# A change to a kernel

A Trainium2 kernel in Tile. Each change is traced through the code before it is run; then its result is given, and at the end why.

## The inputs

From the reference program:

~~~python
D_MODEL = 1024
BATCH = 1
SEQ = 512
DEPTH = 1
ROPE_THETA = 500000.0
NORM_EPS = 1e-6
BLOCK_Q = 128
MLA_HEADS = 8
MLA_NOPE_DIM = 64
MLA_ROPE_DIM = 32
MLA_QK_DIM = MLA_NOPE_DIM + MLA_ROPE_DIM
MLA_V_DIM = 64
MLA_Q_RANK = 384
MLA_KV_RANK = 256
MLA_WIDTH = MLA_HEADS * MLA_V_DIM
DIFF_HEADS = 4
DIFF_HEAD_DIM = 64
DIFF_V_DIM = 2 * DIFF_HEAD_DIM
DIFF_ROT_DIM = DIFF_HEAD_DIM // 4
DIFF_QK_WIDTH = DIFF_HEADS * 2 * DIFF_HEAD_DIM
DIFF_WIDTH = DIFF_HEADS * DIFF_V_DIM
N_BRANCHES = 2
IN_SIZES = (MLA_Q_RANK, MLA_KV_RANK, MLA_ROPE_DIM, DIFF_QK_WIDTH, DIFF_QK_WIDTH, DIFF_WIDTH, N_BRANCHES * D_MODEL)
IN_WIDTH = MLA_Q_RANK + MLA_KV_RANK + MLA_ROPE_DIM + 2 * DIFF_QK_WIDTH + DIFF_WIDTH + N_BRANCHES * D_MODEL
FFN_HIDDEN = ((-(-8 * D_MODEL // 3) + 255) // 256) * 256
CHUNK = 64
Q_BLOCK = 128
HEAD_DIM = 64
FOX_HEADS = 8
DSA_HEADS = 8
IDX_HEADS = 8
IDX_DIM = 32
TOPK_MAX = 256
ROPE_FRACTION = 4
D_FF = 2816
N_SUBLAYERS = 3
FOX_WIDTH = FOX_HEADS * HEAD_DIM
def setup_inputs(seed=0):
    out = dict(first_inputs(seed))
    for name, value in second_inputs(seed + 1).items():
        if name != "x":
            out[name + "_2"] = value
    return out
def setup_inputs(seed=0):
    import zlib
    import numpy as np
    out = dict(_drawn_inputs(seed))
    spreads = {}
    factors = {'norm_mix_g': 3.104,
     'b_gate': 3.25,
     'mla_q_norm_g': 8.0,
     'mla_kv_norm_g': 8.0,
     'diff_lambda_k1': 8.0,
     'diff_lambda_q2': 8.0,
     'diff_subln_g': 6.659,
     'norm_ffn_g': 4.01,
     'norm_final_g': 2.887,
     'ada_b_2': 3.695,
     'norm_g_2': 4.34,
     'fox_f_bias_2': 64.0,
     'fox_qk_g_2': 8.0,
     'dsa_qk_g_2': 8.0}
    for name, (base, spread) in spreads.items():
        noise = np.random.default_rng([zlib.crc32(name.encode()), seed]).standard_normal(out[name].shape)
        drawn = base * np.exp(spread * noise) if base else spread * noise
        out[name] = jnp.asarray(drawn.astype(out[name].dtype))
    for name, factor in factors.items():
        out[name] = (out[name] * factor).astype(out[name].dtype)
    return out
~~~

## The kernel

This version passes the check below. Parts that the changes do not touch are left out, as marked.

~~~python
import logging
import math
from contextlib import ExitStack
import numpy as np
import concourse.bass as bass
import concourse.tile as tile
from concourse import mybir
from concourse._compat import with_exitstack
F32 = mybir.dt.float32
F32R = mybir.dt.float32r
I32 = mybir.dt.int32
AF = mybir.ActivationFunctionType
OP = mybir.AluOpType
AX = mybir.AxisListType
P = 128
S = 512
NT = S // P
D = 1024
KD = D // P
FF = 2816
KF = FF // P
EPS = 1e-6
BIG = 1.0e30
CHUNK = 64
TOPK = 128
WST, WHL = 3, 3
HEAD, TAIL = 3, 3
LAT1, LAT2 = 1600.0, 3900.0
_VROWS = [("b_gate", 16), ("mla_q_norm_g", 3), ("mla_kv_norm_g", 2),
          ("diff_subln_g", 1), ("norm_ffn_g", 8), ("norm_final_g", 8), ("norm_g_2", 24), ("c_2", 8)]
_VOFF = {}
# ... lines 32 to 35 left out
_VFOX = _o
_VN = _o + 2
# ... lines 38 to 43 left out
C_TRI, C_CAU, C_CHK, C_ONE, C_FR = 0, 128, 640, 768, 896
C_FOX = C_FR + NF1 + NF2
C_SEL = C_FOX + 18
C_N = C_SEL + P
# ... lines 48 to 66 left out
def tile_two_blocks(ctx: ExitStack, tc: tile.TileContext, A: dict, out: bass.AP, dbg=None, stop=None):
    nc = tc.nc
    PE, ACT, DVE, POOL, SP = nc.tensor, nc.scalar, nc.vector, nc.gpsimd, nc.sync
    PSUM = bass.MemoryType.PSUM
    dbg = dbg or {}
    def bc(ap, shape):
        return ap.to_broadcast(shape)
    def flat(name):
        ap = A[name]
        n = 1
        for s in ap.shape:
            n *= s
        return ap.tensor, ap.offset, n
    def rows(name, n0=0, n=None):
        t, o, tot = flat(name)
        n = tot // P if n is None else n
        return bass.AP(tensor=t, offset=o + n0 * P, ap=[[P, n], [1, P]])
    def bcast_rows(name, off, n):
        t, o, _ = flat(name)
        return bass.AP(tensor=t, offset=o + off, ap=[[0, P], [1, n]])
    def dump(name, ap):
        if name in dbg:
            SP.dma_start(dbg[name], ap)
    def mark(n):
        if "marks" in dbg:
            dbg["marks"].append((n, int(nc.get_next_instruction_name().split("-")[1])))
    const = ctx.enter_context(tc.tile_pool(name="const", bufs=1))
    xp = ctx.enter_context(tc.tile_pool(name="xp", bufs=1))
    hp = ctx.enter_context(tc.tile_pool(name="hp", bufs=1))
    wp = ctx.enter_context(tc.tile_pool(name="wp", bufs=1))
    tp = ctx.enter_context(tc.tile_pool(name="tp", bufs=1))
    pp = ctx.enter_context(tc.tile_pool(name="pp", bufs=1, space=PSUM))
    def psd():
        return pp.tile([P, 512], F32, name="psd", tag="d", bufs=4)
    def pst():
        return pp.tile([P, 512], F32, name="pst", tag="tr", bufs=1)
    def pss():
        return pp.tile([P, 512], F32, name="pss", tag="s", bufs=2)
    def pso():
        return pp.tile([P, 512], F32, name="pso", tag="o", bufs=1)
    HALVES = ((0, 256), (256, 512))
    WHOLE = ((0, 512),)
    w_in = A["w_in"][0]
    w_in2 = A["w_in_2"][0]
    ctx.enter_context(tc.manual_schedule(engines={mybir.EngineType.PE}))
    clock = [0.0]
    agenda = []
    def pe(ns):
        clock[0] += ns
        while agenda and agenda[0][0] <= clock[0]:
            agenda.pop(0)[1]()
    def later(ns, f):
        agenda.append((clock[0] + ns, f))
        agenda.sort(key=lambda a: a[0])
    def flush():
        while agenda:
            agenda.pop(0)[1]()
    p0 = ExitStack()
    pre = p0.enter_context(tc.tile_pool(name="pre", bufs=1))
    ident = const.tile([P, P], F32, name="ident")
    SP.dma_start(ident, A["ident"])
    vm = pre.tile([8, P], F32, name="vm")
    ACT.dma_start(vm, rows("norm_mix_g"))
    xN = pre.tile([P, NT, D], F32, name="xN")
# ... lines 131 to 133 left out
    CC = const.tile([P, C_N], F32, name="CC")
    POOL.dma_start(CC, A["consts"])
    dsag = const.tile([P, 2, 64], F32, name="dsag")
    POOL.dma_start(dsag.rearrange("p a b -> p (a b)"), bcast_rows("dsa_qk_g_2", 0, 128))
    foxb = const.tile([P, 8], F32, name="foxb")
# ... lines 139 to 141 left out
    chk = CC[:, C_CHK:C_CHK + P]
    def causal(t):
        return CC[:, C_CAU + 384 - P * t:C_CAU + 512]
    def parts(pool, n, tag, rows_=P, cols_=S):
        return [(pool.tile([rows_, cols_], F32R, name=f"{tag}h{k}", tag=f"{tag}h{k}"),
                 pool.tile([rows_, cols_], F32R, name=f"{tag}l{k}", tag=f"{tag}l{k}")) for k in range(n)]
    mark("setup")
    gm = const.tile([P, 8], F32, name="gm")
    ps = pst()
# ... lines 151 to 167 left out
    def rsqrt_of(v, n):
        nt_ = tp.tile([P, 3, n], F32, name="nt_", tag=f"nt{n}", bufs=2)
        y, u, nv = nt_[:, 0], nt_[:, 1], nt_[:, 2]
        DVE.tensor_scalar(u.bitcast(I32), v.bitcast(I32), 1, None, op0=OP.logical_shift_right)
        DVE.tensor_scalar(y.bitcast(I32), u.bitcast(I32), -1.0, float(0x5f3759df), op0=OP.mult, op1=OP.add)
        DVE.tensor_scalar(nv, v, -0.5, None, op0=OP.mult)
        for _ in range(3):
            DVE.tensor_tensor(u, y, y, op=OP.mult)
            DVE.tensor_tensor(u, u, nv, op=OP.mult)
            DVE.scalar_tensor_tensor(y, u, 1.5, y, op0=OP.add, op1=OP.mult)
        return y
    def rstd_of(ssum, n, width):
        v = tp.tile([P, n], F32, name="v_", tag=f"v{n}", bufs=2)
        DVE.tensor_scalar(v, ssum, 1.0 / width, EPS, op0=OP.mult, op1=OP.add)
        return rsqrt_of(v, n)
    def load_w(W, r0, nk, c0, ncol, eng=None):
        st = wp.tile([P, 1024], F32, name="wst", tag="wst", bufs=WST)
# ... lines 185 to 190 left out
        hi = wp.tile([P, 1024], F32R, name="whi", tag="whi", bufs=WHL)
        lo = wp.tile([P, 1024], F32R, name="wlo", tag="wlo", bufs=WHL)
# ... lines 193 to 196 left out
    def split(kt, m):
        r, k0 = [], 0
        while k0 < kt:
            n = min(m, kt - k0)
            r.append((k0, n))
            k0 += n
        return r
    def col_pieces(W, kt, c0, eng=None):
        n = -(-kt // 8)
        per = -(-kt // n)
        r = []
        for k0, n_ in split(kt, per):
            hi, lo = load_w(W, k0 * P, n_, c0, P, eng)
            r += [(hi[:, k], lo[:, k]) for k in range(n_)]
        return r
    def mm3(ps, a, b, first, last):
        PE.matmul(ps, a[0], b[0], start=first, stop=False)
        PE.matmul(ps, a[0], b[1], start=False, stop=False)
        PE.matmul(ps, a[1], b[0], start=False, stop=last)
    def sl(a, s):
        return a[0][:, s], a[1][:, s]
    def gemm_T(items, acts, kt):
        for W, c0, ev in items:
            ws = col_pieces(W, kt, c0)
            ps = psd()
            for k in range(kt):
                mm3(ps, ws[k], acts[k], k == 0, k == kt - 1)
                if k == kt - 1:
                    ev(ps, 0, S)
                pe(648)
                yield 648
    def gemm_T_halves(items, acts, kt, after=None, k_outer=False):
        ws = [col_pieces(W, kt, c0, POOL if k_outer else None) for W, c0, _ in items]
        for a, b in HALVES:
# ... lines 231 to 246 left out
            if after:
                after(a, b)
    def gemm_N(*a):
        run(gemm_Ng(*a))
    def gemm_Ng(W, c0, ncol, acts, kt, evac):
        pq = [psd() for _ in range(NT)]
        for k0, nk in split(kt, 1024 // ncol):
            hi, lo = load_w(W, k0 * P, nk, c0, ncol)
            for t in range(NT):
                for k in range(nk):
                    mm3(pq[t][:, :ncol], sl(acts[k0 + k], slice(t * P, (t + 1) * P)), (hi[:, k], lo[:, k]),
                        k0 + k == 0, k0 + k == kt - 1)
                    if k0 + k == kt - 1:
                        evac(pq[t][:, :ncol], t)
                    ns = 3 * max(107.0, ncol / 2.4)
                    pe(ns)
                    yield ns
    def run(g):
        for _ in g:
            pass
    def weave(main, fill):
        debt = 0.0
        for want in main:
            debt += want
            while debt > 0:
                n = next(fill, None)
                if n is None:
                    break
                debt -= n
        run(fill)
    def chain(*gs):
        for g in gs:
            if callable(g):
                g()
            else:
                yield from g
    def bcast_tok(r, cols):
        ps = pss()
        for i, c in enumerate(cols):
            PE.transpose(ps[:, i * P:(i + 1) * P], r[:, c:c + 1].to_broadcast([P, P]), ident)
        return ps
    class Stat:
        def __init__(self, name):
            self.acc = tp.tile([P, S], F32, name="acc" + name, tag="acc" + name, bufs=1)
            self.seen = set()
        def add(self, x, a, b, scale=1.0):
            for a, b, o in ([(a, b, 0)] if b - a <= 256 else [(a, a + 256, 0), (a + 256, b, 256)]):
                xx = x[:, o:o + b - a]
                if a not in self.seen:
                    ACT.activation(self.acc[:, a:b], xx, AF.Square, scale=scale)
                    self.seen.add(a)
                else:
                    sq = tp.tile([P, b - a], F32, name="sq", tag="sq", bufs=2)
                    ACT.activation(sq, xx, AF.Square, scale=scale)
                    DVE.tensor_tensor(self.acc[:, a:b], self.acc[:, a:b], sq, op=OP.add)
        def sums(self, a, b, ps, c0):
            for i in range((b - a) // P):
                s = a + i * P
                PE.matmul(ps[:, c0 + i:c0 + i + 1], self.acc[:, s:s + P], ones[:, 0:1],
                          start=True, stop=True)
    def norm_half(x, R, a, b, g, sh, acts):
        for k in range(KD):
            xn = tp.tile([P, b - a], F32, name="xn", tag="xn", bufs=2)
            hi, lo = acts[k]
            DVE.scalar_tensor_tensor(xn, x[k][:, a:b], g(k), R, op0=OP.mult, op1=OP.mult)
            if sh is None:
                ACT.activation(hi[:, a:b], xn, AF.Copy)
                DVE.tensor_tensor(lo[:, a:b], xn, hi[:, a:b].bitcast(F32), op=OP.subtract)
            else:
                ACT.activation(hi[:, a:b], xn, AF.Identity, bias=sh(k))
                DVE.scalar_tensor_tensor(lo[:, a:b], xn, sh(k), hi[:, a:b].bitcast(F32),
                                         op0=OP.add, op1=OP.subtract)
    def norm_T(x, stat, g, sh):
        acts = parts(hp, KD, "h")
        def half(a, b):
            def first():
                pv = pst()
                stat.sums(a, b, pv, 0)
                r = rstd_of(pv[:, 0:2], 2, D)
                later(LAT2, lambda: second(r))
            def second(r):
                R = bcast_tok(r, (0, 1))
                norm_half(x, R[:, :b - a], a, b, g, sh, acts)
            later(LAT1, first)
        return acts, half
    def apply_rope(ap, x, H, o, half, tab):
# ... lines 333 to 337 left out
        tt = [ap.tile([P, 512], F32, name="rp", tag="sc", bufs=3)[:, :n].rearrange(
            "p (t h i) -> p t h i", t=NT, h=H) for _ in range(3)]
        DVE.tensor_tensor(tt[0], x1, cb, op=OP.mult)
        DVE.tensor_tensor(tt[1], x2, sb, op=OP.mult)
        DVE.tensor_tensor(tt[2], x1, sb, op=OP.mult)
        DVE.tensor_tensor(x1, tt[0], tt[1], op=OP.subtract)
        DVE.tensor_tensor(x2, x2, cb, op=OP.mult)
        DVE.tensor_tensor(x2, x2, tt[2], op=OP.add)
    def turn(src, rows_, hi, lo, scale=None, bank=psd):
        ps = bank()
        for t in range(NT):
            PE.transpose(ps[:rows_, t * P:(t + 1) * P], src(t), ident)
        if scale is None:
            ACT.activation(hi, ps[:rows_], AF.Copy)
            DVE.tensor_tensor(lo, ps[:rows_], hi.bitcast(F32), op=OP.subtract)
        else:
            ACT.activation(hi, ps[:rows_], AF.Copy, scale=scale)
            DVE.scalar_tensor_tensor(lo, ps[:rows_], scale, hi.bitcast(F32), op0=OP.mult, op1=OP.subtract)
    def head_parts(pool, src, rows_, nm, scale=None, bank=psd):
        hi = pool.tile([P, S], F32R, name=nm + "h", tag=nm + "h", bufs=2)
        lo = pool.tile([P, S], F32R, name=nm + "l", tag=nm + "l", bufs=2)
        turn(src, rows_, hi[:rows_], lo[:rows_], scale, bank)
        return hi, lo
    def attention(ap, maps, fill):
        n = len(maps) * NT
        qk, st, ex_late, exs = {}, {}, [], {}
        def prep(m):
            if m < len(maps):
                p = maps[m]["prep"]
                qk[m] = p() if p else qk[m - 1]
                if maps[m]["extra"]:
                    ex_late.append((m, maps[m]["extra"]))
        def scores(i):
            m, t = divmod(i, NT)
            M = maps[m]
            q, k = qk[m]
            w = P * (t + 1)
            qs = slice(t * P, (t + 1) * P)
            st[i] = [one_map(M, m, t, q, k, w, qs, *r) for r in zip(M["rows"], M["sums"])]
            if "pair" in M:
                M["pair"](t, *(sc[:, :w] for sc in st[i]))
            st[i] = st[i][0]
        def one_map(M, m, t, q, k, w, qs, rows, sums):
            r0, r1 = rows
            ps = pss()
            PE.matmul(ps[:, :w], q[0][r0:r1, qs], k[0][r0:r1, :w], start=True, stop=False)
# ... lines 384 to 392 left out
            sc = ap.tile([P, S], F32, name="sc", tag="sc", bufs=3)
            mn = ap.tile([P, 1], F32, name="mn", tag="mn", bufs=4)
            DVE.tensor_tensor_reduce(sc[:, :w], ps[:, :w], M["mask"](t), scale=1.0, scalar=3.0e38,
                                     op0=OP.add, op1=OP.min, accum_out=mn)
            ACT.activation(sc[:, :w], sc[:, :w], AF.Exp, bias=mn, scale=-1.0,
                           accum_out=sums[:, t:t + 1])
            return sc
        def turned(i):
            t = i % NT
            w = P * (t + 1)
            pt = pst()
            for j in range(t + 1):
                PE.transpose(pt[:, j * P:(j + 1) * P], st[i][:, j * P:(j + 1) * P], ident)
            pe(107.0 * (t + 1))
            pT = ap.tile([P, S], F32, name="pT", tag="pT", bufs=2)
            (ACT.copy if t % 2 else DVE.tensor_copy)(pT[:, :w], pt[:, :w])
            st[i] = pT
        po = {}
        def values(i):
            m, t = divmod(i, NT)
            M = maps[m]
            if t == 0:
                po[m] = pso()
            pT = st.pop(i)
            for j in range(t + 1):
                PE.matmul(M["po"](po[m], t), pT[:, j * P:(j + 1) * P], M["V"](j), start=j == 0, stop=j == t)
            pe(213.0 * (t + 1))
            if t == NT - 1:
                M["done"](po.pop(m))
        prep(0)
        for i in range(n + 2):
            if i < n:
                scores(i)
            yield fill * 0.5
            if 0 <= i - 1 < n:
                turned(i - 1)
            if i % NT == 1 and i < n:
                prep(i // NT + 1)
            yield fill * 0.25
            if 0 <= i - 2 < n:
                values(i - 2)
            yield fill * 0.25
    MOD = const.tile([P, 72], F32, name="MOD")
    ada = A["ada_w_2"][0]
    ada_state = {"i": 0}
    def ada_group(fp):
# ... lines 439 to 442 left out
        acc = fp.tile([P, 512], F32, name="ada", tag="ada", bufs=2)
        for q in range(4):
            st = wp.tile([P, 1024], F32, name="wst", tag="wst", bufs=WST)
            v = st.rearrange("p (k c) -> p k c", k=2)
            SP.dma_start(v, ada[q * 256:q * 256 + 256, i * 512:i * 512 + 512].rearrange("(k p) c -> p k c", p=P))
            for k in range(2):
                kc = cond[:, 2 * q + k:2 * q + k + 1]
                if q + k == 0:
                    DVE.tensor_scalar(acc, v[:, k], kc, None, op0=OP.mult)
                else:
                    DVE.scalar_tensor_tensor(acc, v[:, k], kc, acc, op0=OP.mult, op1=OP.add)
        v = fp.tile([P, 512], F32, name="ada", tag="ada", bufs=2)
        DVE.transpose(v, acc)
        g = i % 6
        if g == 0:
            ada_state["sums"] = fp.tile([P, 96], F32, name="ada_red", tag="ada_red", bufs=2)
        ada_red = ada_state["sums"]
        DVE.tensor_reduce(ada_red[:, 16 * g:16 * g + 16], v.rearrange("p (c j) -> p c j", j=32), axis=AX.X, op=OP.add)
        def columns():
            s = i // 6
            ps = pso()
            PE.matmul(ps[:, :96], CC[:, C_SEL:C_SEL + P], ada_red, start=True, stop=True)
            for q in range(4):
                r = slice(32 * q, 32 * q + 32)
                DVE.tensor_tensor(MOD[r, 24 * s:24 * s + 24],
                                  ps[r, :96].rearrange("p (c q) -> p c q", q=4)[:, :, q],
                                  VC[r, 128 + 24 * s:128 + 24 * s + 24], op=OP.add)
            mods(s)
        if g == 5:
            later(9000, columns)
    def ffn(x, acts, w1, w3, w2, gate, stat_add, after, tick=None):
        with tc.tile_pool(name="ffn", bufs=1, reuse_waits="tile") as fp:
            hid = parts(fp, KF, "f")
            sil = {}
            def ev_gate(m):
                def ev(ps, a, b):
                    if a == 0:
                        sil[m] = fp.tile([P, S], F32, name="sil", tag="sil", bufs=2)
                    ACT.activation(sil[m][:, a:b], ps, AF.Silu)
                return ev
            def ev_up(m):
                def ev(ps, a, b):
                    hf = fp.tile([P, b - a], F32, name="hf", tag="hf", bufs=2)
                    DVE.tensor_tensor(hf, ps, sil[m][:, a:b], op=OP.mult)
                    hi, lo = hid[m]
                    ACT.activation(hi[:, a:b], hf, AF.Copy)
                    DVE.tensor_tensor(lo[:, a:b], hf, hi[:, a:b].bitcast(F32), op=OP.subtract)
                return ev
# ... lines 491 to 498 left out
            def ev_down(m):
                def ev(ps, a, b):
                    if gate is None:
                        DVE.tensor_tensor(x[m][:, a:b], ps, x[m][:, a:b], op=OP.add)
                    else:
                        DVE.scalar_tensor_tensor(x[m][:, a:b], ps, gate(m), x[m][:, a:b],
                                                 op0=OP.mult, op1=OP.add)
                    stat_add(m, a, b)
                return ev
# ... lines 508 to 510 left out
    s0 = const.tile([P, NT], F32, name="s0")
    for t in range(NT):
        sqj = pre.tile([P, D], F32, name="sqj", tag="sqj", bufs=1)
        ACT.activation(sqj, xN[:, t], AF.Square, accum_out=s0[:, t:t + 1])
    r0 = const.tile([P, NT], F32, name="r0")
    DVE.tensor_copy(r0, rstd_of(s0, NT, D))
    def sumsq_heads(x, H, dim, pool, n=NT):
        ss = tp.tile([P, n * H], F32, name="ss", tag=f"ss{n * H}", bufs=2)
        per = min(n, max(1, 512 // (H * dim)))
        for t in range(0, n, per):
            sq = pool.tile([P, 512], F32, name="sqh", tag="pT", bufs=2)
            v = sq[:, :per * H * dim].rearrange("p (t h d) -> p t h d", t=per, h=H)
            ACT.activation(v, x[:, t:t + per], AF.Square)
            DVE.tensor_reduce(ss[:, t * H:(t + per) * H].rearrange("p (t h) -> p t h", t=per), v,
                              axis=AX.X, op=OP.add)
        return ss
    def gate_items(W, c0, dst, bias, R=None):
        def mk(m):
            def ev(ps, a, b):
                d = dst(m)[:, a:b]
                if R is not None:
                    DVE.tensor_tensor(d, ps, R[:, a:b], op=OP.mult)
                    ACT.activation(d, d, AF.Tanh, scale=0.5, bias=bias(m))
                else:
                    ACT.activation(d, ps, AF.Tanh, scale=0.5)
            return ev
        return [(W, c0 + m * P, mk(m)) for m in range(KD)]
    def merge_first(t2):
        def mk(m):
            def ev(ps, a, b):
                d = t2[m][:, a:b]
                DVE.scalar_tensor_tensor(d, d, 1.0, ps, op0=OP.add, op1=OP.mult)
            return ev
        return mk
    nB = 10
    def merge(ap, t1, t2, mg):
        def mk(m):
            def ev(ps, a, b):
                sm = ap.tile([P, S], F32, name="sm", tag="sc", bufs=3)
                DVE.scalar_tensor_tensor(sm, t1[m], 1.0, ps, op0=OP.add, op1=OP.mult)
                DVE.tensor_tensor(sm, sm, t2[m], op=OP.add)
                hi = ap.tile([P, S], F32R, name="mgh", tag="T2", bufs=8)
                lo = ap.tile([P, S], F32R, name="mgl", tag="B", bufs=nB)
                ACT.activation(hi, sm, AF.Copy)
                DVE.tensor_tensor(lo, sm, hi.bitcast(F32), op=OP.subtract)
                mg.append((hi, lo))
            return ev
# ... lines 558 to 560 left out
    with tc.tile_pool(name="a1", bufs=1, reuse_waits="tile") as ap:
        sums = ap.tile([P, 64], F32, name="sums")
        rs = ap.tile([P, 64], F32, name="rs")
        v1 = ap.tile([P, P], F32, name="v1", tag="T2", bufs=8)
        v2 = ap.tile([P, P], F32, name="v2", tag="T2", bufs=8)
        for n, c in _VROWS:
            POOL.dma_start(v1[_VOFF[n]:_VOFF[n] + c, :], rows(n))
        t_, o_, _ = flat("fox_qk_g_2")
# ... lines 569 to 573 left out
        pi = ap.tile([8, P], I32, name="pi", tag="T2", bufs=8)
        POOL.dma_start(pi[0:4, :], rows("positions"))
        POOL.dma_start(pi[4:8, :], rows("positions_2"))
        lamv = ap.tile([P, 4, 64], F32, name="lamv", tag="T2", bufs=8)
# ... lines 578 to 580 left out
        PJ = ap.tile([P, NT, 1568], F32, name="PJ", tag="PJ")
        def ev_pj(g):
            def ev(ps, t):
                ACT.activation(PJ[:, t, 392 * g:392 * g + 392], ps, AF.Copy, scale=r0[:, t:t + 1])
            return ev
        gemm_N(w_in, o1, 392, h, KD, ev_pj(0))
        mark("tables")
        VC = const.tile([P, 128 + 72 + 8], F32, name="VC")
        ps = pst()
        PE.transpose(ps[:, :_VN], v1[:_VN, :], ident[:_VN, :_VN])
        PE.transpose(ps[:, 128:200], v2[:72, :], ident[:72, :72])
        pf = ap.tile([8, P], F32, name="pf", tag="T2", bufs=8)
# ... lines 593 to 597 left out
        def col(name, k=0):
            o = _VOFF[name] + k
            return VC[:, o:o + 1]
        derived = const.tile([P, 32], F32, name="derived")
# ... lines 602 to 606 left out
        foxgq = derived[:, 17:18]
        DVE.tensor_scalar(foxgq, VC[:, _VFOX:_VFOX + 1], -0.125, None, op0=OP.mult)
        foxgk = VC[:, _VFOX + 1:_VFOX + 2]
        cond = derived[:, 18:26]
        ACT.activation(cond, VC[:, _VOFF["c_2"]:_VOFF["c_2"] + 8], AF.Silu)
        NFA = NF1 + NF2
        rope = const.tile([P, 2, NT, NFA], F32, name="rope")
        ang = ap.tile([P, NT, NFA], F32, name="ang", tag="T2", bufs=8)
# ... lines 615 to 617 left out
        kk = ap.tile([P, NT, NFA], F32, name="kk", tag="T2", bufs=8)
        MAGIC = 12582912.0
        DVE.tensor_scalar(kk, ang, 1.0 / (2.0 * math.pi), MAGIC, op0=OP.mult, op1=OP.add)
        DVE.tensor_scalar(kk, kk, MAGIC, None, op0=OP.subtract)
# ... lines 622 to 631 left out
        def table(o, half):
            return rope[:, 0, :, o:o + half], rope[:, 1, :, o:o + half]
        lam4 = const.tile([P, 4], F32, name="lam4")
        lj = ap.tile([P, 64], F32, name="lj", tag="T2", bufs=8)
# ... lines 636 to 645 left out
        R0 = ap.tile([P, S], F32, name="R0")
        ACT.copy(R0, bcast_tok(r0, range(NT)))
        mark("ropediff")
        krN = ap.tile([P, NT, 1, 32], F32, name="krN")
# ... lines 650 to 657 left out
        B = lambda nm: ap.tile([P, S], F32R, name=nm, tag="B", bufs=nB)
        t2 = [ap.tile([P, S], F32, name=f"t2_{m}", tag="T2", bufs=8) for m in range(KD)]
        oTd = [(xp.tile([P, S], F32R, name=f"odh{k}", tag=f"x{2 * k}"),
                xp.tile([P, S], F32R, name=f"odl{k}", tag=f"x{2 * k + 1}")) for k in range(4)]
        def mk_diff(hh):
            s0_, s1_ = (sums[:, 8 * hh + 4 * i:8 * hh + 4 * i + 4] for i in range(2))
            r0_, r1_ = (rs[:, 8 * hh + 4 * i:8 * hh + 4 * i + 4] for i in range(2))
            def prep():
                q = head_parts(ap, lambda t: dqN[:, t, 2 * hh:2 * hh + 2].rearrange("p h d -> p (h d)"), P, "q", -0.125)
                k = head_parts(ap, lambda t: dkN[:, t, 2 * hh:2 * hh + 2].rearrange("p h d -> p (h d)"), P, "k")
                return q, k
            def pair(t, p0, p1):
                c = slice(t, t + 1)
                DVE.reciprocal(r1_[:, c], s1_[:, c])
                DVE.scalar_tensor_tensor(r1_[:, c], r1_[:, c], nlam, s0_[:, c], op0=OP.mult, op1=OP.mult)
                DVE.scalar_tensor_tensor(p0, p1, r1_[:, c], p0, op0=OP.mult, op1=OP.add)
            def done(po):
                DVE.reciprocal(r0_, s0_)
                o = ap.tile([P, NT, P], F32, name="odN", tag="oN", bufs=2)
                DVE.tensor_tensor(o, po.rearrange("p (t d) -> p t d", t=NT), r0_[:, :, None].to_broadcast([P, NT, P]),
                                  op=OP.mult)
                rd = rstd_of(sumsq_heads(o[:, :, None, :], 1, P, ap), NT, P)
                DVE.tensor_tensor(o, o, rd[:, :, None].to_broadcast([P, NT, P]), op=OP.mult)
                later(7000, lambda: turn(lambda t: o[:, t], P, oTd[hh][0], oTd[hh][1], g08))
            return dict(prep=prep, rows=[(0, 64), (64, 128)], mask=causal,
                        V=lambda j: dvN[:, j, hh], po=lambda p, t: p[:, t * P:(t + 1) * P],
                        sums=[s0_, s1_], extra=None, pair=pair, done=done)
        maps = [mk_diff(hh) for hh in range(4)]
# ... lines 686 to 688 left out
        def lat_items(c0, n, dst, g, stat):
            def mk(m):
                def ev(ps, a, b):
                    hi, lo = dst[m]
                    stat.add(ps, 0, S)
                    ACT.activation(hi, ps, AF.Copy, scale=col(g, m))
                    DVE.scalar_tensor_tensor(lo, ps, col(g, m), hi.bitcast(F32), op0=OP.mult, op1=OP.subtract)
                return ev
            return [(w_in, c0 + m * P, mk(m)) for m in range(n)]
        filler = chain(gemm_T(lat_items(0, 3, qlT, "mla_q_norm_g", sq_), h, KD),
                       gemm_T(lat_items(384, 2, klT, "mla_kv_norm_g", sk_), h, KD),
                       gemm_T(gate_items(w_in, 2208 + 1024, lambda m: t2[m],
                                         lambda m: hb[:, 8 + m:9 + m], R0), h, KD))
# ... lines 702 to 706 left out
        vl = ap.tile([P, 8], F32, name="vl")
        r02 = ap.tile([P, 8], F32, name="r02")
# ... lines 709 to 711 left out
        DVE.tensor_tensor(vl, vl, r02, op=OP.mult)
        DVE.tensor_scalar(vl, vl, EPS, None, op0=OP.add)
        y = rsqrt_of(vl, 8)
        rl = ap.tile([P, 8], F32, name="rl")
# ... lines 716 to 719 left out
        mqk = ap.tile([P, NT, 1536], F32, name="mqk", tag="PJ")
        mqN = mqk[:, :, 0:768].rearrange("p t (h d) -> p t h d", h=8)
        mkN = mqk[:, :, 768:1536].rearrange("p t (h d) -> p t h d", h=8)
        mvN = ap.tile([P, NT, 8, 64], F32, name="mvN")
# ... lines 724 to 727 left out
        def ev_kv(hf):
            def ev(ps, t):
                v = ps.rearrange("p (h d) -> p h d", h=4)
                s = rl[:, 4 + t:5 + t]
                ACT.activation(mkN[:, t, 4 * hf:4 * hf + 4, 0:64], v[:, :, 0:64], AF.Copy, scale=s)
                ACT.activation(mvN[:, t, 4 * hf:4 * hf + 4, :], v[:, :, 64:128], AF.Copy, scale=s)
            return ev
# ... lines 735 to 741 left out
        def t1_of(m):
            while len(t1) <= m:
                t1.append(ap.tile([P, S], F32, name="t1", tag="B", bufs=nB))
            return t1[m]
        oTm = {}
        def pair_done(hh, c, on, oT_at):
            def done(po):
                r = rs[:, c:c + 4]
                DVE.reciprocal(r, sums[:, c:c + 4])
                if hh % 2 == 0:
                    on[hh // 2] = ap.tile([P, NT, 2, 64], F32, name="oN", tag="oN", bufs=2)
                o = on[hh // 2]
                DVE.tensor_tensor(o[:, :, hh % 2], po[:, :256].rearrange("p (t d) -> p t d", t=NT),
                                  r[:, :, None].to_broadcast([P, NT, 64]), op=OP.mult)
                if hh % 2:
                    hi, lo = oT_at(hh // 2)
                    later(2500, lambda: turn(lambda t: o[:, t].rearrange("p h d -> p (h d)"), P, hi, lo))
            return done
        on = {}
        oTm = [(xp.tile([P, S], F32R, name=f"omh{k}", tag=f"x{2 * k}"),
                xp.tile([P, S], F32R, name=f"oml{k}", tag=f"x{2 * k + 1}")) for k in range(4)]
        def mk_mla(hh):
            c = 32 + hh * 4
            def prep():
                q = head_parts(ap, lambda t: mqN[:, t, hh], 96, "q")
                k = head_parts(ap, lambda t: mkN[:, t, hh], 96, "k")
                return q, k
            return dict(prep=prep, rows=[(0, 96)], mask=causal, V=lambda j: mvN[:, j, hh],
                        po=lambda p, t: p[:, t * 64:t * 64 + 64], sums=[sums[:, c:c + 4]], extra=None,
                        done=pair_done(hh, c, on, lambda k: oTm[k]))
        m2 = merge_first(t2)
        brd = [(A["w_branch_diff"][0], m * P, m2(m)) for m in range(KD)]
        filler = chain(gemm_T(brd, oTd, 4), gemm_T(gate_items(w_in, 2208, t1_of, lambda m: hb[:, m:m + 1], R0), h, KD))
        for _ in range(8):
            next(filler)
        weave(attention(ap, [mk_mla(hh) for hh in range(8)], 45.0e3 / 34), filler)
# ... lines 778 to 782 left out
        x = [xp.tile([P, S], F32, name=f"x{k}", tag=f"x{k}") for k in range(KD)]
        mark("out1")
        st = Stat("a")
        def ev_out1(m):
            def ev(ps, a, b):
                DVE.scalar_tensor_tensor(x[m][:, a:b], ps, 0.5, x[m][:, a:b], op0=OP.mult, op1=OP.add)
                st.add(x[m][:, a:b], a, b)
            return ev
        its = [(A["w_out"][0], m * P, ev_out1(m)) for m in range(KD)]
        def xT(k):
            xr = ap.tile([P, NT, P], F32, name="xr", tag="pT", bufs=2)
            SP.dma_start(xr, xsrc[:, :, k * P:(k + 1) * P])
            def f():
                ps = pss()
                for t in range(NT):
                    PE.transpose(ps[:, t * P:(t + 1) * P], xr[:, t], ident)
                ACT.copy(x[k], ps)
            return f
# ... lines 801 to 807 left out
    def both(m, a, b):
        st1.add(x[m][:, a:b], a, b)
        st2.add(x[m][:, a:b], a, b, scale=col("norm_final_g", m))
    GS = const.tile([P, 24], F32, name="GS")
    G5 = const.tile([P, 24], F32, name="G5")
    def gs(s):
        return lambda k: GS[:, 8 * s + k:8 * s + k + 1]
    def shf(s):
        return lambda k: MOD[:, 24 * s + k:24 * s + k + 1]
    def mods(s):
        o = _VOFF["norm_g_2"] + 8 * s
        DVE.scalar_tensor_tensor(GS[:, 8 * s:8 * s + 8], MOD[:, 24 * s + 8:24 * s + 16], 1.0, VC[:, o:o + 8],
                                 op0=OP.add, op1=OP.mult)
        DVE.tensor_scalar(G5[:, 8 * s:8 * s + 8], MOD[:, 24 * s + 16:24 * s + 24], 0.5, None, op0=OP.mult)
    GF = const.tile([P, 8], F32, name="GF")
    def half_final(a, b):
# ... lines 824 to 826 left out
        def first():
# ... lines 828 to 830 left out
            v = tp.tile([P, 4], F32, name="vf", tag="vf", bufs=2)
            q = tp.tile([P, 2], F32, name="qf", tag="qf", bufs=2)
# ... lines 833 to 839 left out
        def second(y, q):
            R2 = bcast_tok(q, (0, 1))
            R1 = bcast_tok(y, (0, 1))
            norm_half(x, R2[:, :b - a], a, b, lambda k: GF[:, k:k + 1], shf(0), half_final.h)
            for k in range(KD):
                DVE.scalar_tensor_tensor(x[k][:, a:b], x[k][:, a:b], col("norm_final_g", k), R1[:, :b - a],
                                         op0=OP.mult, op1=OP.mult)
        later(LAT1, first)
    def tick(every, last):
        def f(i, fp):
            if i % every == 0 and ada_state["i"] < last:
                ada_group(fp)
        return f
    ffn(x, h, A["w_ffn_gate"][0], A["w_ffn_up"][0], A["w_ffn_down"][0], None, both, half_final, tick(6, 6))
    h = half_final.h
    mark("ffn2")
    def one_stat(st):
        return lambda m, a, b: st.add(x[m][:, a:b], a, b)
    st = Stat("a")
    nxt = {}
    def half_mix(a, b):
        if a == 0:
            nxt["h"], nxt["f"] = norm_T(x, st, gs(1), shf(1))
        nxt["f"](a, b)
    ffn(x, h, A["ffn1_w1_2"][0], A["ffn1_w3_2"][0], A["ffn1_w2_2"][0],
        lambda m: G5[:, m:m + 1], one_stat(st), half_mix, tick(3, 18))
    h = nxt["h"]
    nB = 8
    with tc.tile_pool(name="a2", bufs=1, reuse_waits="tile") as ap:
        sums = ap.tile([P, 64], F32, name="sums")
        rs = ap.tile([P, 64], F32, name="rs")
        t2 = [ap.tile([P, S], F32, name=f"t2_{m}", tag="T2", bufs=8) for m in range(KD)]
        gate_a = gate_items(w_in2, 2480, lambda m: t2[m], None)
        gemm_T_halves(gate_a[:HEAD], h, KD, k_outer=True)
        flush()
        mark("small")
        smN = ap.tile([P, NT, 432], F32, name="smN")
        gemm_N(w_in2, ((1536, 8), (2056, 424)), 432, h, KD, lambda ps, t: ACT.copy(smN[:, t], ps))
        mark("logsig")
        ffb = ap.tile([P, NT, 8], F32, name="ffb")
        DVE.tensor_tensor(ffb, smN[:, :, 0:8], foxb[:, None, :].to_broadcast([P, NT, 8]), op=OP.add)
        lg = [ap.tile([P, 32], F32, name=f"lg{i}") for i in range(4)]
        z = ffb.rearrange("p t h -> p (t h)")
        DVE.tensor_scalar(lg[0], z, -1.0, None, op0=OP.mult)
        DVE.tensor_tensor(lg[0], lg[0], z, op=OP.min)
        ACT.activation(lg[0], lg[0], AF.Exp)
        DVE.tensor_scalar(lg[1], lg[0], 1.0, None, op0=OP.add)
        ACT.activation(lg[2], lg[1], AF.Ln)
        DVE.tensor_scalar(lg[3], lg[1], -1.0, None, op0=OP.add)
        DVE.tensor_tensor(lg[3], lg[0], lg[3], op=OP.subtract)
        DVE.reciprocal(lg[1], lg[1])
        DVE.tensor_tensor(lg[3], lg[3], lg[1], op=OP.mult)
        DVE.tensor_tensor(lg[2], lg[2], lg[3], op=OP.add)
        DVE.scalar_tensor_tensor(lg[2], z, 0.0, lg[2], op0=OP.min, op1=OP.subtract)
# ... lines 894 to 900 left out
        DVE.tensor_scalar(iwN, iwN, 8 ** -0.5, None, op0=OP.mult)
        def head_norm(x, H):
            r = rstd_of(sumsq_heads(x, H, 64, ap), NT * H, 64)
            DVE.tensor_tensor(x, x, r.rearrange("p (t h) -> p t h", t=NT)[:, :, :, None].to_broadcast(
                [P, NT, H, 64]), op=OP.mult)
        mark("projfox")
        fqN = ap.tile([P, NT, 8, 64], F32, name="fqN", tag="A0")
        fkN = ap.tile([P, NT, 8, 64], F32, name="fkN", tag="A1")
        fvN = ap.tile([P, NT, 8, 64], F32, name="fvN", tag="A2")
        gemm_N(w_in2, 0, 512, h, KD, lambda ps, t: ACT.copy(fqN[:, t].rearrange("p h d -> p (h d)"), ps))
        head_norm(fqN, 8)
        Fs = ap.tile([P, NT, 32], F32, name="Fs")
        Fr = ap.tile([P, NT, 8], F32R, name="Fr")
        Ff = ap.tile([P, NT, 8], F32, name="Ff")
        FT = ap.tile([32, S], F32, name="FT")
        FM = ap.tile([32, S], F32R, name="FM")
        fc = CC[:32, C_FOX:C_FOX + 18]
        def fsum():
            psF = pso()
            for t in range(NT):
                for u in range(t + 1):
                    PE.matmul(psF[:, 8 * t:8 * t + 8], tri if u == t else ones, lg[2][:, 8 * u:8 * u + 8],
                              start=u == 0, stop=u == t)
            DVE.tensor_copy(Ff, psF[:, :32].rearrange("p (t h) -> p t h", t=NT))
            ACT.activation(Fr, Ff, AF.Copy)
            for i in (0, 2):
                DVE.tensor_copy(Fs[:, :, 8 * i:8 * i + 8], Fr.bitcast(F32))
                DVE.tensor_tensor(Fs[:, :, 8 * i + 8:8 * i + 16], Ff, Fr.bitcast(F32), op=OP.subtract)
            later(4000, frows)
        def frows():
            psx = pso()
            for t in range(NT):
                PE.transpose(psx[:32, t * P:(t + 1) * P], Fs[:, t], ident)
            ACT.copy(FT, psx[:32])
            DVE.tensor_scalar(FM, FT, fc[:, 16:17], fc[:, 17:18], op0=OP.mult, op1=OP.add)
        iq, ik = [], []
        ik4 = ap.tile([P, NT, 4, 32], F32, name="ik4", tag="pT", bufs=2)
        DVE.tensor_copy(ik4, ikN.to_broadcast([P, NT, 4, 32]))
        def turn_iq(k):
            iq.append(head_parts(ap, lambda t: iqN[:, t, 4 * k:4 * k + 4].rearrange("p h d -> p (h d)"), P, "q",
                                 bank=pst))
        def turn_ik():
            ik.extend(head_parts(ap, lambda t: ik4[:, t].rearrange("p h d -> p (h d)"), P, "k", bank=pst))
        later(1000, lambda: turn_iq(0))
        later(4000, lambda: turn_iq(1))
        later(7000, turn_ik)
        later(10000, fsum)
        gemm_N(w_in2, 512, 512, h, KD, lambda ps, t: ACT.copy(fkN[:, t].rearrange("p h d -> p (h d)"), ps))
        head_norm(fkN, 8)
        mark("index")
        bias = [chk] + [ap.tile([P, P * (t + 1)], F32, name=f"wk{t}") for t in range(1, NT)]
        def index():
            for t in range(1, NT):
                w = P * (t + 1)
                qs = slice(t * P, (t + 1) * P)
                wk = bias[t]
                for hh in range(8):
                    rr = slice(32 * (hh % 4), 32 * (hh % 4) + 32)
                    tpos = (32 * (hh % 4), 0)
                    ah, al = iq[hh // 4]
                    ps = pss()
                    PE.matmul(ps[:, :w], ah[rr, qs], ik[0][rr, :w], start=True, stop=False, tile_position=tpos)
                    PE.matmul(ps[:, :w], ah[rr, qs], ik[1][rr, :w], start=False, stop=False, tile_position=tpos)
                    PE.matmul(ps[:, :w], al[rr, qs], ik[0][rr, :w], start=False, stop=True, tile_position=tpos)
                    rl_ = ap.tile([P, S], F32, name="rl_", tag="sc", bufs=3)
                    ACT.activation(rl_[:, :w], ps[:, :w], AF.Relu, scale=32 ** -0.5)
                    if hh == 0:
                        DVE.tensor_scalar(wk, rl_[:, :w], iwN[:, t, 0:1], None, op0=OP.mult)
                    else:
                        DVE.scalar_tensor_tensor(wk, rl_[:, :w], iwN[:, t, hh:hh + 1], wk, op0=OP.mult, op1=OP.add)
                    yield 850
                DVE.tensor_tensor(wk[:, w - P:], wk[:, w - P:], chk, op=OP.subtract)
        weave(index(), gemm_Ng(w_in2, 1024, 512, h, KD,
                               lambda ps, t: ACT.copy(fvN[:, t].rearrange("p h d -> p (h d)"), ps)))
        def keep_round(t, r):
            wk = bias[t]
            m8 = ap.tile([P, 8], F32, name="m8", tag="m8", bufs=2)
            DVE.max(out=m8, in_=wk)
            DVE.match_replace(out=wk, in_to_replace=m8, in_values=wk, imm_value=-3.0e38)
            if r == TOPK // 8 - 1:
                w = P * (t + 1)
                DVE.tensor_scalar(wk, wk, -2.0e38, BIG, op0=OP.is_gt, op1=OP.mult)
                DVE.tensor_tensor(wk[:, w - P:], wk[:, w - P:], chk, op=OP.add)
        rounds = [(t, r) for t in range(1, NT) for r in range(TOPK // 8)]
        mark("attfox")
        on = {}
        B = lambda nm: ap.tile([P, S], F32R, name=nm, tag="B", bufs=nB)
        oTf = [(B("ofh"), B("ofl")) for _ in range(4)]
        def mk_fox(hh):
            def prep():
                g = hh // 2
                q = head_parts(ap, lambda t: fqN[:, t, 2 * g:2 * g + 2].rearrange("p h d -> p (h d)"), P, "q", foxgq)
                k = head_parts(ap, lambda t: fkN[:, t, 2 * g:2 * g + 2].rearrange("p h d -> p (h d)"), P, "k", foxgk)
                return q, k
            def extra():
                fs = ap.tile([32, S], F32R, name="fs", tag="fs", bufs=1)
                DVE.tensor_scalar(fs, FT, fc[:, hh:hh + 1], fc[:, 8 + hh:9 + hh], op0=OP.mult, op1=OP.add)
                return fs, FM
            i = hh % 2
            return dict(prep=prep if i == 0 else None, rows=[(64 * i, 64 * i + 64)], mask=causal,
                        V=lambda j: fvN[:, j, hh], po=lambda p, t: p[:, t * 64:t * 64 + 64],
                        sums=[sums[:, 4 * hh:4 * hh + 4]], extra=extra,
                        done=pair_done(hh, 4 * hh, on, lambda k: oTf[k]))
        filler = chain(gemm_T(gate_a[HEAD:], h, KD))
        weave(attention(ap, [mk_fox(hh) for hh in range(8)], 25.5e3 / 34), filler)
        for t, r in rounds:
            keep_round(t, r)
        mark("projdsa")
        dqN = ap.tile([P, NT, 8, 64], F32, name="dq2N", tag="A0")
        gemm_N(w_in2, 1544, 512, h, KD, lambda ps, t: ACT.copy(dqN[:, t].rearrange("p h d -> p (h d)"), ps))
        head_norm(dkN, 1)
        for t in range(NT):
            DVE.tensor_tensor(dkN[:, t], dkN[:, t], dsag[:, 1:2, :], op=OP.mult)
        apply_rope(ap, dkN, 1, 0, 8, table(NF1, 8))
        head_norm(dqN, 8)
        for t in range(NT):
            DVE.tensor_tensor(dqN[:, t], dqN[:, t], dsag[:, 0:1, :].to_broadcast([P, 8, 64]), op=OP.mult)
        apply_rope(ap, dqN, 8, 0, 8, table(NF1, 8))
        dk2 = ap.tile([P, NT, 2, 64], F32, name="dk2", tag="pT", bufs=2)
        DVE.tensor_copy(dk2, dkN.to_broadcast([P, NT, 2, 64]))
        mark("brfox")
        m2 = merge_first(t2)
        run(gemm_T([(A["w_br_fox_2"][0], m * P, m2(m)) for m in range(KD)], oTf, 4))
        kk_ = head_parts(ap, lambda t: dk2[:, t].rearrange("p h d -> p (h d)"), P, "k")
        mark("attdsa")
        t1 = []
        on = {}
        oTs = [ap.tile([P, 4, S], F32R, name=f"oTs{i}", tag=f"A{i + 1}") for i in range(2)]
        def mk_dsa(hh):
            def prep():
                g = hh // 2
                return head_parts(ap, lambda t: dqN[:, t, 2 * g:2 * g + 2].rearrange("p h d -> p (h d)"), P, "q",
                                  -0.125), kk_
            i = hh % 2
            c = 32 + 4 * hh
            return dict(prep=prep if i == 0 else None, rows=[(64 * i, 64 * i + 64)], mask=lambda t: bias[t],
                        V=lambda j: dvN[:, j], po=lambda p, t: p[:, t * 64:t * 64 + 64],
                        sums=[sums[:, c:c + 4]], extra=None,
                        done=pair_done(hh, c, on, lambda k: (oTs[0][:, k], oTs[1][:, k])))
        filler = chain(gemm_T(gate_items(w_in2, 3504, t1_of, None), h, KD))
        weave(attention(ap, [mk_dsa(hh) for hh in range(8)], 33.0e3 / 34), filler)
        mark("brdsa")
        mg = []
        m1 = merge(ap, t1, t2, mg)
        run(gemm_T([(A["w_br_dsa_2"][0], m * P, m1(m)) for m in range(KD)],
                   [(oTs[0][:, k], oTs[1][:, k]) for k in range(4)], 4))
        mark("out2")
        st = Stat("a")
        def ev_out2(m):
            def ev(ps, a, b):
                DVE.scalar_tensor_tensor(x[m][:, a:b], ps, G5[:, 8 + m:9 + m], x[m][:, a:b], op0=OP.mult, op1=OP.add)
                st.add(x[m][:, a:b], a, b)
            return ev
        its = [(A["w_out_2"][0], m * P, ev_out2(m)) for m in range(KD)]
        run(gemm_T(its[:-TAIL], mg, KD))
        h, half = norm_T(x, st, gs(2), shf(2))
        gemm_T_halves(its[-TAIL:], mg, KD, half)
    mark("ffn3")
    outv = out[0].rearrange("(t p) d -> p t d", p=P)
    def finish(m, a, b):
        later(1500, lambda: finish_(m, a, b))
    def finish_(m, a, b):
        ps = pst()
        ot = tp.tile([P, S], F32, name="ot", tag="accb", bufs=1)
        n = (b - a) // P
        for i in range(n):
            PE.transpose(ps[:, i * P:(i + 1) * P], x[m][:, a + i * P:a + (i + 1) * P], ident)
        ACT.copy(ot[:, :b - a], ps[:, :b - a])
        SP.dma_start(outv[:, a // P:b // P, m * P:(m + 1) * P], ot[:, :b - a].rearrange("p (t d) -> p t d", t=n))
    ffn(x, h, A["ffn2_w1_2"][0], A["ffn2_w3_2"][0], A["ffn2_w2_2"][0], lambda m: G5[:, 16 + m:17 + m], finish, None)
    flush()
_OUT = ((1, S, D), "float32")
def kernel(**inputs):
# ... lines 1074 to 1077 left out
    try:
# ... lines 1079 to 1083 left out
        for name, a in feeds.items():
            arrays[f"in_{name}_dram"] = a
            aps[name] = nc.dram_tensor(f"in_{name}_dram", a.shape, mybir.dt.from_np(a.dtype),
                                       kind="ExternalInput").ap()
        o = nc.dram_tensor("out_0_dram", _OUT[0], mybir.dt.from_np(np.dtype(_OUT[1])), kind="ExternalOutput").ap()
# ... lines 1089 to 1095 left out
~~~

## The check

Each version is built for the chip and then run in the instruction-level simulator with its race detector on. The run must end, and the outputs must be finite and agree with the reference within bounds. A version can fail by a data race, a semaphore race, a deadlock, NaN or inf, wrong values, a read of memory that it has not written, or a refusal by the build. The simulator fills memory that was never written with NaN and refuses most reads of bytes that still belong to an earlier tile. Tile gives a tile its slot at its first write; tiles of one tag take their slots in the order in which the code first writes them, while other ready work may be reordered; a deadlock over slots is found when the kernel is built. The race detector takes semaphore waits and drains, with what follows from them, as order. Queue order serves between TensorE's matmuls and transposes, except in the row-tile case below; on another engine it does not order a compute instruction's write after an earlier compute instruction's read, whatever the distance. It also counts as data races, when nothing orders them, two engines on one PSUM bank and 32-partition quadrant, reads included; two matmuls from different row tiles of one tiling mode into one bank and quadrant; and two Pool instructions in which different Q7 cores both read or both write the same 16 partitions, the cores being counted from each operand's start partition. A wait on an engine's compute instruction covers its earlier compute instructions. Most reads of SBUF or PSUM bytes last written under another tensor's name are refused, padding included.

## Change 1, to the kernel above

~~~diff
--- before.py
+++ after.py
@@ -358,6 +358,12 @@
         lo = pool.tile([P, S], F32R, name=nm + "l", tag=nm + "l", bufs=2)
         turn(src, rows_, hi[:rows_], lo[:rows_], scale, bank)
         return hi, lo
+    def early(M, ns):
+        f = M["prep"]
+        def g():
+            qk = f(pst)
+            M["prep"] = lambda: qk
+        later(ns, g)
     def attention(ap, maps, fill):
         n = len(maps) * NT
         qk, st, ex_late, exs = {}, {}, [], {}
@@ -945,11 +951,10 @@
         later(4000, lambda: turn_iq(1))
         later(7000, turn_ik)
         later(10000, fsum)
-        gemm_N(w_in2, 512, 512, h, KD, lambda ps, t: ACT.copy(fkN[:, t].rearrange("p h d -> p (h d)"), ps))
-        head_norm(fkN, 8)
         mark("index")
         bias = [chk] + [ap.tile([P, P * (t + 1)], F32, name=f"wk{t}") for t in range(1, NT)]
         def index():
+            yield 12000
             for t in range(1, NT):
                 w = P * (t + 1)
                 qs = slice(t * P, (t + 1) * P)
@@ -970,8 +975,34 @@
                         DVE.scalar_tensor_tensor(wk, rl_[:, :w], iwN[:, t, hh:hh + 1], wk, op0=OP.mult, op1=OP.add)
                     yield 850
                 DVE.tensor_tensor(wk[:, w - P:], wk[:, w - P:], chk, op=OP.subtract)
-        weave(index(), gemm_Ng(w_in2, 1024, 512, h, KD,
-                               lambda ps, t: ACT.copy(fvN[:, t].rearrange("p h d -> p (h d)"), ps)))
+        on = {}
+        B = lambda nm: ap.tile([P, S], F32R, name=nm, tag="B", bufs=nB)
+        oTf = [(B("ofh"), B("ofl")) for _ in range(4)]
+        def mk_fox(hh):
+            def prep(bank=psd):
+                g = hh // 2
+                q = head_parts(ap, lambda t: fqN[:, t, 2 * g:2 * g + 2].rearrange("p h d -> p (h d)"), P, "q", foxgq,
+                               bank)
+                k = head_parts(ap, lambda t: fkN[:, t, 2 * g:2 * g + 2].rearrange("p h d -> p (h d)"), P, "k", foxgk,
+                               bank)
+                return q, k
+            def extra():
+                fs = ap.tile([32, S], F32R, name="fs", tag="fs", bufs=1)
+                DVE.tensor_scalar(fs, FT, fc[:, hh:hh + 1], fc[:, 8 + hh:9 + hh], op0=OP.mult, op1=OP.add)
+                return fs, FM
+            i = hh % 2
+            return dict(prep=prep if i == 0 else None, rows=[(64 * i, 64 * i + 64)], mask=causal,
+                        V=lambda j: fvN[:, j, hh], po=lambda p, t: p[:, t * 64:t * 64 + 64],
+                        sums=[sums[:, 4 * hh:4 * hh + 4]], extra=extra,
+                        done=pair_done(hh, 4 * hh, on, lambda k: oTf[k]))
+        maps = [mk_fox(hh) for hh in range(8)]
+        def after_fk():
+            head_norm(fkN, 8)
+        weave(index(), chain(
+            gemm_Ng(w_in2, 512, 512, h, KD, lambda ps, t: ACT.copy(fkN[:, t].rearrange("p h d -> p (h d)"), ps)),
+            after_fk, lambda: early(maps[0], 14000),
+            gemm_Ng(w_in2, 1024, 512, h, KD, lambda ps, t: ACT.copy(fvN[:, t].rearrange("p h d -> p (h d)"), ps))))
+        flush()
         def keep_round(t, r):
             wk = bias[t]
             m8 = ap.tile([P, 8], F32, name="m8", tag="m8", bufs=2)
@@ -983,26 +1014,11 @@
                 DVE.tensor_tensor(wk[:, w - P:], wk[:, w - P:], chk, op=OP.add)
         rounds = [(t, r) for t in range(1, NT) for r in range(TOPK // 8)]
         mark("attfox")
-        on = {}
-        B = lambda nm: ap.tile([P, S], F32R, name=nm, tag="B", bufs=nB)
-        oTf = [(B("ofh"), B("ofl")) for _ in range(4)]
-        def mk_fox(hh):
-            def prep():
-                g = hh // 2
-                q = head_parts(ap, lambda t: fqN[:, t, 2 * g:2 * g + 2].rearrange("p h d -> p (h d)"), P, "q", foxgq)
-                k = head_parts(ap, lambda t: fkN[:, t, 2 * g:2 * g + 2].rearrange("p h d -> p (h d)"), P, "k", foxgk)
-                return q, k
-            def extra():
-                fs = ap.tile([32, S], F32R, name="fs", tag="fs", bufs=1)
-                DVE.tensor_scalar(fs, FT, fc[:, hh:hh + 1], fc[:, 8 + hh:9 + hh], op0=OP.mult, op1=OP.add)
-                return fs, FM
-            i = hh % 2
-            return dict(prep=prep if i == 0 else None, rows=[(64 * i, 64 * i + 64)], mask=causal,
-                        V=lambda j: fvN[:, j, hh], po=lambda p, t: p[:, t * 64:t * 64 + 64],
-                        sums=[sums[:, 4 * hh:4 * hh + 4]], extra=extra,
-                        done=pair_done(hh, 4 * hh, on, lambda k: oTf[k]))
+        mark("attfox2")
         filler = chain(gemm_T(gate_a[HEAD:], h, KD))
-        weave(attention(ap, [mk_fox(hh) for hh in range(8)], 25.5e3 / 34), filler)
+        for _ in range(4):
+            next(filler)
+        weave(attention(ap, maps, 23.0e3 / 34), filler)
         for t, r in rounds:
             keep_round(t, r)
         mark("projdsa")
~~~

### Trace

1. Hunks in order.
   - New `early(M, ns)`: a delayed call of `M["prep"]` with bank `pst` (tag "tr", 1 buffer), then replacement of `M["prep"]`.
   - The blocking `gemm_N` for `fkN` and its `head_norm` are removed; `index()` gains `yield 12000` at its start.
   - `on`, `B`, `oTf` and `mk_fox` move up; `prep` takes `bank=psd`; `maps` is built early. The filler of `weave(index(), ...)` becomes fk gemm, `after_fk`, `early(maps[0], 14000)`, fv gemm; then `flush()`. Tags touched: "qh/ql/kh/kl" (2 buffers), "tr" (1), "d" (4), "pT" (2), "s" (2).
   - The old definitions go; a mark is added; four filler steps precede the fox attention, whose fill falls from 25.5e3/34 to 23.0e3/34.

2. Are `iq` and `ik` filled before `index()` reads them? Python lists are indexed at trace time, so a late callback would fail. Let C0 be the clock at the four `later` calls. For 512 columns each gemm step is `3 * max(107.0, ncol / 2.4)` = 640 ns. There are 4 chunks x 4 token tiles x 2 k = 32 steps, 20480 ns. The first `yield 12000` makes `weave` run ceil(12000/640) = 19 steps. `turn_iq(0)` fires at step 2, `turn_iq(1)` at step 7 (4480), `turn_ik` at step 11 (7040), `fsum` at step 16 (10240). The first index matmul comes after step 19. Both lists are complete, because every callback is due before 12160.

3. `fsum` at 10240 schedules `frows` for 14240, so it fires at step 23 (14720), now among index matmuls. It uses `pso`, while index uses `pss`, the gemm uses `psd`, and nothing open there holds `pso` after `DVE.tensor_copy(Ff, ...)` has read it. The index matmuls are row tiles, but `frows` writes another bank, so the row-tile rule about one bank is not met. Two successive index tiles in one `pss` slot are separated by the ACT Relu read that releases the slot.

4. The risky place is `early`. `iq[0]` and `iq[1]` fill both "qh" and both "ql" slots. The early q is the third tile and takes `iq[0]`'s slot, so its ACT write waits for every reader of `iq[0]`, including readers traced later. PE is under `manual_schedule`, so its order is the code order. The early k transposes need the only "tr" bank, released only after q's ACT and DVE reads. If any `iq[0]` matmul came after those transposes on PE, there would be a cycle. When does the callback fire?
   The chain resumes after the 32nd yield, with the clock at C0 + 20480, and registers 34480. 34480/640 = 53.9, so it fires at step 54, the 22nd fv step.
   The index demand before its last matmul (t=3, hh=7) is 12000 + 23*850 = 31550, so 50 steps are emitted by then. The last read of `iq[0]` (t=3, hh=3) comes after 12000 + 19*850 = 28150, i.e. 44 steps. All index matmuls are therefore traced before step 54. `index()` never calls `pe`, and neither do `turn`, `fsum` or `frows`, so nothing else moves the clock. The cycle does not arise, with four steps of margin.

5. The k side: `ik` holds one slot of "kh" and "kl", and the early k takes the second. For slots, it waits on nothing but the "tr" bank. `turn_ik` was that bank's preceding user, and its readers are independent of later PE work.

6. PSUM tag "d" at step 54: fv's four `pq` tiles hold all four buffers and none is evacuated before the last chunk. A `psd` here would deadlock, but `f(pst)` passes the other bank through `head_parts` to `turn`, whose `ps = bank()` uses it. At the fk to fv change, fv's first tile waits for fk's ACT copy of tile 0, whose matmuls are already traced. No cycle there.

7. `after_fk` runs `head_norm(fkN, 8)` after all 32 fk steps and their evacuations. Its `sq` tiles use "pT" next to `ik4`. `ik4` is last read by `turn_ik` at step 11, so PE need not advance past anything later for that slot. `rstd_of` and `ss` use "nt32", "v32" and "ss32" with two buffers each, all consumed within the call. The early k transposes read `fkN` after these DVE writes in trace order, and Tile orders tracked tiles. `fqN` was written and normalised before.

8. Names and closures. `chain` tests `callable(g)`: the gemm generators are not callable, and the two functions are called lazily, so `early` reads `maps[0]["prep"]` after `maps` exists. `f(pst)` fits `prep(bank=psd)`. In `g`, `qk` is local and `M["prep"] = lambda: qk` returns that pair. Fox attention's `prep(0)` calls it with no argument. The callback has fired by 40960 and `flush()` follows anyway. `maps[0]["extra"]` is untouched. `on` is handed to `pair_done` as an object when the dicts are built, so its rebinding later does no harm. `oTf` gets slots only at first write, in the callback that `done` registers, as in the former order.

9. Slots after that: map 1 has `prep=None` and takes `qk[0]`. `prep(2)` at i=5 takes `iq[1]`'s q slot and `ik`'s k slot, both free of readers by then. Its `psd` sits beside one gemm_T tile, within four.

10. The shorter fill could move the last `pair_done` callback (`later(2500, ...)`, default `psd`) relative to the `projdsa` `gemm_N`, which holds four "d" tiles. If it fired after `pq[3]`'s first write it would need a fifth slot. The filler has 5 items x 8 = 40 steps of 648.
   Before: demand at the last `done` is 25500 - 187.5 = 25312, giving 40 steps. After: 4 + ceil((23000 - 169)/648) = 4 + 36 = 40. The filler is exhausted in both cases, so the callback fires at `projdsa` step ceil(2500/640) = 4, after `pq[0]` and `pq[1]` are first written. The order is pq0, pq1, turn, pq2, pq3: the fifth waits only for the turn's ACT and DVE reads. Unchanged and acyclic.

11. The four advance filler steps open one `psd` and do half of the first gate item. No agenda entry is pending after `flush()`, and `prep(0)` now asks for no bank. `t2` tiles, `h` and the weight tags keep their sizes, so no space is added.

12. Operands: `turn` with `foxgq` and `foxgk` runs the same ACT scale and DVE scalar forms as before, only reading another PSUM bank. ACT and DVE both read that bank, and DVE also reads `hi`, which ACT writes, so the pair is ordered by data. The body of `one_map` is partly left out; its printed inputs are the same values.

13. Weighing: the arithmetic is the same work in another order. The riskiest new access is the early q write over `iq[0]`'s slot with k's transposes behind it on the single "tr" bank. It is closed by `early(maps[0], 14000)` landing at step 54, against at most 50 steps before the last index matmul. No fault was found; the forecast is a pass, the residual risk being a slot cycle.

Verdict before the run: it passes the check (chance of passing: 88 in 100).

### Result

The version passed the check.

## Why change 1 passed

A near version deadlocked:

~~~text
DeadlockException: Deadlock detected!
Tile fs_10877 (needed by I-10878, InstTensorScalarPtr from kernel.py::1003) is waiting for a slot of tag 'fs' (without tag= or offset=, a tile's tag is its name) of pool 'a2' (bufs=1); all of that tag's slots are held by fs_10797.
Tile pst_10618 (needed by I-10619, InstMatmult from kernel.py::349) is waiting for a slot of tag 'tr' of pool 'pp' (bufs=1); all of that tag's slots are held by pst_10609.
Tile qh_10607 (needed by I-10614, InstActivation from kernel.py::354) is waiting for a slot of tag 'qh' (without tag= or offset=, a tile's tag is its name) of pool 'a2' (bufs=2); all of that tag's slots are held by qh_10255, qh_10279.
[cut]
~~~

From that version to this one (the hunks that bear on the fault; one other is left out):

~~~diff
--- before.py
+++ after.py
@@ -952,9 +952,8 @@
         later(7000, turn_ik)
         later(10000, fsum)
-        gemm_N(w_in2, 512, 512, h, KD, lambda ps, t: ACT.copy(fkN[:, t].rearrange("p h d -> p (h d)"), ps))
-        head_norm(fkN, 8)
         mark("index")
         bias = [chk] + [ap.tile([P, P * (t + 1)], F32, name=f"wk{t}") for t in range(1, NT)]
         def index():
+            yield 12000
             for t in range(1, NT):
                 w = P * (t + 1)
@@ -1009,9 +997,23 @@
                         done=pair_done(hh, 4 * hh, on, lambda k: oTf[k]))
         maps = [mk_fox(hh) for hh in range(8)]
-        early(maps[0], 10000)
-        weave(index(), gemm_Ng(w_in2, 1024, 512, h, KD,
-                               lambda ps, t: ACT.copy(fvN[:, t].rearrange("p h d -> p (h d)"), ps)))
+        def after_fk():
+            head_norm(fkN, 8)
+        weave(index(), chain(
+            gemm_Ng(w_in2, 512, 512, h, KD, lambda ps, t: ACT.copy(fkN[:, t].rearrange("p h d -> p (h d)"), ps)),
+            after_fk, lambda: early(maps[0], 14000),
+            gemm_Ng(w_in2, 1024, 512, h, KD, lambda ps, t: ACT.copy(fvN[:, t].rearrange("p h d -> p (h d)"), ps))))
+        flush()
+        def keep_round(t, r):
+            wk = bias[t]
+            m8 = ap.tile([P, 8], F32, name="m8", tag="m8", bufs=2)
+            DVE.max(out=m8, in_=wk)
+            DVE.match_replace(out=wk, in_to_replace=m8, in_values=wk, imm_value=-3.0e38)
+            if r == TOPK // 8 - 1:
+                w = P * (t + 1)
+                DVE.tensor_scalar(wk, wk, -2.0e38, BIG, op0=OP.is_gt, op1=OP.mult)
+                DVE.tensor_tensor(wk[:, w - P:], wk[:, w - P:], chk, op=OP.add)
+        rounds = [(t, r) for t in range(1, NT) for r in range(TOPK // 8)]
+        mark("attfox")
         mark("attfox2")
-        flush()
         filler = chain(gemm_T(gate_a[HEAD:], h, KD))
         for _ in range(4):
~~~

The weakest place is `early(maps[0], 14000)`. Its q tile is the third of tag "qh" (two buffers), so it needs the slot of `iq[0]`. Its k transposes queue on PE behind the single "tr" bank, which q's evacuation must release. PE follows code order, so an `iq[0]` matmul placed after those transposes closes a cycle.

Here the callback is registered only after the 32 fk steps, which puts it at step 54 (34560 against 34480). The last `iq[0]` group (t=3, hh=3) is emitted after 44 steps, the last index group after 50.

The near version used `early(maps[0], 10000)` at the start of a weave over the fv gemm alone, with no initial yield. The callback fires at step 16, after 12 of 24 index groups; the t=3 groups that read `iq[0]` come later. The message matches: `qh_10607` waits for `qh_10255, qh_10279`, and `pst_10618` waits for `pst_10609`, likely k's transposes behind q's bank. `fs_10877` is likely downstream.

The rule comes from the code (`manual_schedule` on PE, `bufs`) and the message. The build found the deadlock, so no program reached a chip.

The trace in hindsight. Step 4 decided it, and its counts 54, 50 and 44 recount correctly.

Step 4 ends "with four steps of margin": that is the distance to the last index matmul. The cycle it describes needs an `iq[0]` read, and that margin is 54 − 44 = 10 steps.

Step 5 says of early k's "tr" bank "`turn_ik` was that bank's preceding user": false, the preceding user is early q's own `turn`, as step 4 itself had it. That is the link that makes the cycle possible.

Step 10 recounts to 40 filler steps before and after. Step 12 leans on the partly left-out `one_map`. The pass settles the slot doubts of steps 4, 6, 9 and 10 for this build.

To carry over. When a delayed callback takes a slot from a tile still read by a woven loop, and PE is kept in code order, count at which filler step it fires and at which step the loop's last read of that tile is emitted.
